# A change to a kernel

A Trainium2 kernel in raw Bass. Each change is traced through the code before it is run; then its result is given, and at the end why.

## The inputs

From the reference program:

~~~python
D_MODEL = 1024
BATCH = 1
SEQ = 256
DEPTH = 2
CHUNK = 64
N_MIXERS = 2
DA_HEADS = 8
DA_HEAD_DIM = 64
DA_V_DIM = 2 * DA_HEAD_DIM
DA_PROJ = 3 * DA_HEADS * 2 * DA_HEAD_DIM
Q_BLOCK = 128
GLA_HEADS = 4
GLA_KEY_WIDTH = D_MODEL // 2
GLA_VAL_WIDTH = D_MODEL
GLA_DK = GLA_KEY_WIDTH // GLA_HEADS
GLA_DV = GLA_VAL_WIDTH // GLA_HEADS
GLA_PROJ = 2 * GLA_KEY_WIDTH + 2 * GLA_VAL_WIDTH
GLA_GATE_RANK = 16
GLA_TAU = 16.0
FFN_DIM = 2816
N_EXPERTS = 8
TOP_K = 2
EXPERT_DIM = 3584
EXPERT_BLOCK = 256
NORM_EPS = 1e-6
kernel_name = "hybrid_diffattn_gla_moe_adaln_encoder"
_drawn_inputs = setup_inputs
def setup_inputs(seed: int = 0) -> dict:
    key = jax.random.key(seed)
    ks = iter(jax.random.split(key, 40))
    n_a = (DEPTH + 1) // 2
    n_b = DEPTH // 2
    D = D_MODEL
    def nrm(shape, scale):
        return jax.random.normal(next(ks), shape, jnp.float32) * scale
    def gain(shape):
        return 1.0 + nrm(shape, 0.05)
    return {
        "x": nrm((BATCH, SEQ, D), 1.0),
        "c": nrm((BATCH, D), 1.0),
        "ada_w": nrm((DEPTH, D, 6 * D), D ** -0.5),
        "ada_b": nrm((DEPTH, 6 * D), 0.02),
        "norm1_g": gain((DEPTH, D)),
        "norm2_g": gain((DEPTH, D)),
        "da_w_in": nrm((n_a, D, DA_PROJ), D ** -0.5),
        "da_q_gain": gain((n_a, 2, DA_HEAD_DIM)),
        "da_k_gain": gain((n_a, 2, DA_HEAD_DIM)),
        "da_lam_q1": nrm((n_a, DA_HEAD_DIM), 0.1),
        "da_lam_k1": nrm((n_a, DA_HEAD_DIM), 0.1),
        "da_lam_q2": nrm((n_a, DA_HEAD_DIM), 0.1),
        "da_lam_k2": nrm((n_a, DA_HEAD_DIM), 0.1),
        "da_subln_g": gain((n_a, DA_V_DIM)),
        "da_w_out": nrm((n_a, DA_HEADS * DA_V_DIM, D), (DA_HEADS * DA_V_DIM) ** -0.5),
        "gla_w_in": nrm((n_b, D, GLA_PROJ), D ** -0.5),
        "gla_w_a1": nrm((n_b, D, GLA_GATE_RANK), D ** -0.5),
        "gla_w_a2": nrm((n_b, GLA_GATE_RANK, GLA_KEY_WIDTH), GLA_GATE_RANK ** -0.5),
        "gla_b_a": nrm((n_b, GLA_KEY_WIDTH), 0.1),
        "gla_out_g": gain((n_b, GLA_DV)),
        "gla_w_out": nrm((n_b, GLA_VAL_WIDTH, D), GLA_VAL_WIDTH ** -0.5),
        "ffn_w1": nrm((n_a, D, FFN_DIM), D ** -0.5),
        "ffn_w3": nrm((n_a, D, FFN_DIM), D ** -0.5),
        "ffn_w2": nrm((n_a, FFN_DIM, D), FFN_DIM ** -0.5),
        "moe_router": nrm((n_b, D, N_EXPERTS), D ** -0.5),
        "moe_w1": nrm((n_b, N_EXPERTS, D, EXPERT_DIM), D ** -0.5),
        "moe_w3": nrm((n_b, N_EXPERTS, D, EXPERT_DIM), D ** -0.5),
        "moe_w2": nrm((n_b, N_EXPERTS, EXPERT_DIM, D), EXPERT_DIM ** -0.5),
    }
def setup_inputs(seed=0):
    import zlib
    import numpy as np
    out = dict(_drawn_inputs(seed))
    spreads = {}
    factors = {'da_k_gain': 3.006, 'da_lam_q1': 6.995, 'da_lam_k1': 8.0}
    for name, (base, spread) in spreads.items():
        noise = np.random.default_rng([zlib.crc32(name.encode()), seed]).standard_normal(out[name].shape)
        drawn = base * np.exp(spread * noise) if base else spread * noise
        out[name] = __import__('jax').numpy.asarray(drawn.astype(out[name].dtype))
    for name, factor in factors.items():
        out[name] = (out[name] * factor).astype(out[name].dtype)
    return out
~~~

## The kernel

This version passes the check below. Parts that the changes do not touch are left out, as marked.

~~~python
import math
from contextlib import ExitStack
import concourse.bass as bass
from concourse import mybir
ALU = mybir.AluOpType
ACT = mybir.ActivationFunctionType
AX_X = mybir.AxisListType.X
F32 = mybir.dt.float32
F32R = mybir.dt.float32r
I32 = mybir.dt.int32
P = 128
D = 1024
S = 256
TT = S // P
KT = D // P
# ... lines 16 to 27 left out
NE = 8
EF = 3584
FW = 512
FPC = FW // P
ECW = [1024, 1024, 1024, 512]
ECH = len(ECW)
EHALF = EF // FW
NCH = (FFN + FW - 1) // FW
HIDDEN = -1e30
SLOTS = 6
SLOT = KT * FW
# ... lines 39 to 45 stand in the diff
DEPTH = 6
EAHEAD = DEPTH - 1
BASE = "ABAABCBB"
KINDS = BASE + "A" * OVER
# ... lines 50 to 56 stand in the diff
MID_BANKS = {"A": (7, 6), "C": (7, 4)}
WIDE_TURNS = ((2, 3), (0, 1), (1, 7), (0, 1))
def stream_before_experts():
    ada = iter([("ada0", i) for i in range(4, 12)] + [("ada1", i) for i in range(12)])
    order = [("ada0", 2), ("ada0", 0), ("in0", 0), ("in0", 2), ("ada0", 3), ("ada0", 1)]
# ... lines 62 to 69 left out
    for i in range(6):
        order += [("in1", i)]
        if i < 2:
            order += [next(ada)]
    return order + [("out1", i) for i in range(2)]
# ... lines 75 to 80 stand in the diff
    for c in range(ECH):
        if kind == "C":
# ... lines 83 to 100 stand in the diff
    index = {key: i for i, key in enumerate(order)}
    PRE = len(order)
# ... lines 103 to 112 stand in the diff
        if f < NCH:
            for j in range(min(FPC, FT - f * FPC)):
                fpieces += [("w1", f, j), ("w3", f, j)]
# ... lines 116 to 118 left out
    FQ = len(fpieces)
    NQ = 12
    last_slot = {kind: {(what, c): i for i, (what, c, part) in enumerate(orders[kind])} for kind in orders}
    first_slot = {kind: {(what, c): i for i, (what, c, part) in reversed(list(enumerate(orders[kind])))} for kind in orders}
    g_last = {g: PPC * i + PPC - 1 for g, i in last_slot["A"].items()}
# ... lines 124 to 130 stand in the diff
    PT_AT = {"A": g_last["w3", 0] + 5, "C": g_last["w3", 2] + 5}
    XPT_AT = PT_AT["C"] + 3
    GAIN_AT = g_last["w3", 1] + 5
# ... lines 134 to 141 left out
    GROUPS = [(0,), (1, 2), (3,), (4, 5), (6,), (7,)] + [(NE + o,) for o in range(OVER)]
# ... lines 143 to 162 left out
    with ExitStack() as ctx:
        def sb(name, shape, dt=F32):
            return ctx.enter_context(nc.sbuf_tensor(name, shape, dt))
        def sem(name):
            return ctx.enter_context(nc.semaphore(name))
        with ExitStack() as of_mixers:
            def sb_mixer(name, shape):
                return of_mixers.enter_context(nc.sbuf_tensor(name, shape, F32))
# ... lines 171 to 178 left out
        with ExitStack() as of_first:
            h0_hi = of_first.enter_context(nc.sbuf_tensor("h0_hi", [P, KT, S], F32R))
            of_first.enter_context(nc.sbuf_tensor("under_keys", [P, 2 * KT, S], F32))
            h0_lo = of_first.enter_context(nc.sbuf_tensor("h0_lo", [P, KT, S], F32R))
            of_first.enter_context(nc.sbuf_tensor("under_maps", [P, KT * S + P + S + 1024], F32))
# ... lines 184 to 205 left out
        ident = sb("ident", [P, P])
        ones = sb("ones", [P, P])
        slot_no = sb("slot_no", [P, P])
# ... lines 209 to 221 left out
        with ExitStack() as of_work:
            work = of_work.enter_context(nc.sbuf_tensor("work", [P, 2, 2048], F32))
# ... lines 224 to 233 left out
        gate_o = sb("gate_o", [P, TT, OVER])
        pos_o = sb("pos_o", [P, TT, OVER])
        plan = sb("plan", [P, 2, NE])
# ... lines 237 to 244 stand in the diff
            sq = of_trunk.enter_context(nc.sbuf_tensor("sq", [P, KT, S], F32))
            par = of_trunk.enter_context(nc.sbuf_tensor("par", [P, NPAR], F32))
# ... lines 247 to 253 stand in the diff
        X_BANKS = (4, 5, 7, 4)
        H_BANKS = (2, 3, 4, 5)
        psum = [ctx.enter_context(nc.psum_tensor(f"bank{i}", [P, 512], F32)) for i in range(8)]
# ... lines 257 to 358 left out
        slot_left = sem("slot_left")
# ... lines 360 to 366 left out
        s_gg = sem("s_gg")
        s_gge = sem("s_gge")
        s_esl = sem("s_esl")
        s_ea = sem("s_ea")
        s_et = sem("s_et")
        s_hdh = sem("s_hdh")
# ... lines 373 to 389 left out
        s_scb = sem("s_scb")
# ... lines 391 to 433 left out
        silu_e = work[:, 0, 1024:2048].rearrange("p (b n) -> p b n", b=2)
        y_raw = work[:, 0, 1024:2048]
        before, lower_e = work[:, 1, 0:P], earlier_e.rearrange("p (e o) -> p e o", e=NE)
        diag = work[:, 1, 512:1536].rearrange("p (k c) -> p k c", k=KT)
# ... lines 438 to 444 stand in the diff
        hid_1 = [w[:, :, :, :].rearrange("p c b n -> p c (b n)") for w in (hid_hi, hid_lo)]
        beside = (beside_x, beside_out, beside_w, beside_lo)
# ... lines 447 to 454 left out
        def qk_tiles(f):
            buf = (bufA, bufB)[f // 2 % 2]
            first = 4 * (f // 4) + 2 * (f % 2)
# ... lines 458 to 468 left out
        def source(key):
# ... lines 470 to 483 left out
            return chunk_in(t["ffn_" + kind][0], i * FW, n), KT, n
        def slot_view(i, k, n):
            return ring[:, i % SLOTS, 0:k * n].rearrange("p (k n) -> p k n", k=k)
# ... lines 487 to 492 stand in the diff
            n, c0 = ECW[c], 1024 * c
            k = FPC // 2 if n == 1024 else FPC
            w = t["moe_" + what].rearrange("e (j k p) n -> j e p k n", p=P, k=k)
# ... lines 496 to 546 left out
        def hi_piece(Q):
            pair, one = divmod((Q - FQ) % DEPTH, 2)
            return (hi_first, hi_second, hi_third)[pair][:, one, :]
        def lo_piece(Q):
# ... lines 551 to 559 stand in the diff
            return turn_no(m) - (m in MIDS) if m < NE else m - 1
        def down_bank(m):
            return 7 if m in MIDS.values() else 2
        def places_bank(m):
            return 1 if m in MIDS.values() else 7
        def pieces_end(m, end):
            k = next((k for k, segment in enumerate(RUN) if segment[0] == m and segment[2] == end), len(RUN) - 1)
            if m < NE and k + 1 < len(RUN) and KINDS[RUN[k + 1][0]] != "B":
                m, first, end = RUN[k + 1]
            return piece_no(m, PPC * end - 1)
        def places_tile(m, tt):
            return mid_places[:, tt, :] if m in MIDS.values() else Pm[:, tt, columns_of(m)]
        def home(n):
            at = HOMES[n % len(HOMES)]
            return (PRE + at // 2) % SLOTS, at % 2, at - HALVES
        def half_view(n, k, width):
            r, h, further = home(n)
            tile = beside[further] if further >= 0 else ring[:, r, h * 2 * SUB:(h + 1) * 2 * SUB]
            return tile[:, 0:k * width].rearrange("p (k n) -> p k n", k=k)
        def raw_piece(m, q, j):
            i, p = divmod(q, PPC)
            return half_view(half_no(m, i, p // 2), 2, SUB)[:, p % 2, j * PART:(j + 1) * PART]
        def group_of(m):
            return next(g for g, group in enumerate(GROUPS) if m in group)
# ... lines 584 to 590 stand in the diff
        def columns_in(g):
            return sum(CAPS[KINDS[m]] for m in GROUPS[g])
        def is_mid(g):
            return GROUPS[g][0] in MIDS.values()
# ... lines 595 to 612 left out
        def slots_done(m, i):
            return left_no(m, i, 1)
        def turned_columns(j):
            first = j // 2 * 2 * P + j % 2
# ... lines 617 to 622 stand in the diff
            r, h, further = home(n)
            return landed_beside[further] if further >= 0 else (landed, landed_second)[h][r]
        def wait_half(eng, n):
            r, h, further = home(n)
            before = len(range(r, PRE, SLOTS)) if further < 0 and h == 0 else 0
# ... lines 628 to 634 stand in the diff
                eng.wait_ge(slot_left, left_no(m, i, h))
        def load_expert_half(eng, e, kind, i, h, n):
            src = expert_half(e, kind, i, h)
            eng.dma_start(half_view(n, src.shape[1], src.shape[2]), src).then_inc(arrived(n), 16)
        block = ctx.enter_context(nc.Block())
        @block.sync
        def _(sp):
            sp.dma_start(x_rows, t["x"][0].rearrange("(t p) d -> p t d", p=P)).then_inc(s_xin, 16)
            def wait_used(key):
                kind, f = key
                if key in by_columns:
                    sp.wait_ge(s_row, by_columns.index(key) + 1)
# ... lines 647 to 650 left out
                elif key in gkeys:
                    sp.wait_ge(g_lo, 4 * gkeys.index(key) + 4)
                else:
                    sp.wait_ge(s_fill, 2 * proj_rank[key])
            def load(i, key):
                if i >= SLOTS:
                    wait_used(order[i - SLOTS])
# ... lines 658 to 740 left out
        def _(pe):
# ... lines 742 to 1272 left out
            def gather(g, low):
                h = h_lo if low else h_hi
# ... lines 1275 to 1281 stand in the diff
                elif low:
                    pe.wait_ge(s_gh, g + 1)
                per = KT // len(banks)
                for k in range(KT):
                    if low and g == 0 and k == KT // 2:
                        last.then_inc(s_gt_half, 1)
                        pe.wait_ge(s_htl, 4)
                    for tt in range(TT):
                        last = mm(psum[banks[k // per]][:, k % per * n:(k % per + 1) * n],
                                  h[:, tt, k * P:(k + 1) * P], mid_places[:, tt, :] if is_mid(g) else Pm[:, tt, 0:n],
                                  start=(tt == 0), stop=(tt == TT - 1))
                last.then_inc(s_gt, 1)
            def spread(m, host, these=range(4)):
                kind, banks = KINDS[m], SPREAD_BANKS[host]
                done = 4 * out_no(m)
                pe.wait_ge(s_eye, out_no(m) + 1)
                for n in these:
                    tt, half = divmod(n, 2)
                    out, tokens = psum[banks[n]][:, :], slice(tt * P, (tt + 1) * P)
                    rows, own = slice(half * HALF, (half + 1) * HALF), slice(half * 512, (half + 1) * 512)
                    if banks[n] in banks[0:n]:
                        pe.wait_ge(s_scb, done + banks.index(banks[n]) + 1)
# ... lines 1304 to 1319 left out
            def slots_turned(m):
                if m < NE:
                    pe.wait_ge(s_gs, min(m, 1) + 1)
                if KINDS[m] == "C":
                    pe.wait_ge(s_hdl, chunk_no(m, 2) + 1)
                own = [places_tile(m, tt) for tt in range(TT)]
# ... lines 1326 to 1332 stand in the diff
                    if width < P:
                        for tt in range(TT):
                            mm(out[rows, tt * P:(tt + 1) * P], own[tt].bitcast(F32), ident[:], start=True, stop=True)
                    for tt in range(TT):
                        last = mm(out[rows, S:S + 1], own[tt].bitcast(F32), gates_of(m, tt), start=(tt == 0),
                                  stop=(tt == TT - 1))
                return last
            def further_slots_turned(m):
                pe.wait_ge(s_gge, turn_no(m) + 1)
                copies_turned(psum[7], m, [Pm[:, tt, further_columns_of(m)] for tt in range(TT)], XT).then_inc(s_ggx, 1)
            def further_up(m, c, part):
                at = [half_no(m, orders["C"].index((what, c, part)), 0) for what in ("w1", "w3")]
                wait_half(pe, at[1])
                wait_half(pe, at[1] + 1)
                if part == 0:
                    if c:
                        pe.wait_ge(s_xr, c)
                    else:
                        pe.wait_ge(s_hdh, chunk_no(m, c))
                        pe.wait_ge(s_gl, group_of(m) + 1)
                    if c == 2:
                        pe.wait_ge(s_scb, 4 * out_no(MIDS[m]) + 1)
                n, width = (FPC, ECW[c]) if parts_of(c) == 2 else (KT, ECW[c])
                hw = own_width(c)
# ... lines 1357 to 1362 left out
                last.then_inc(slot_left, 1)
            def further_down(m, c, part):
                at = half_no(m, orders["C"].index(("w2", c, part)), 0)
# ... lines 1366 to 1375 left out
            def further_turned(m, c):
                pe.wait_ge(s_xr, c + 1)
                bank = psum[6 if c else 5]
# ... lines 1379 to 1381 left out
            def expert(m, first_slot=0, end_slot=PER, hosted=None):
                kind = KINDS[m]
                begin = PPC * first_slot
                for q in range(begin, PPC * end_slot):
                    i, p = divmod(q, PPC)
                    what, c, part = orders[kind][i]
# ... lines 1388 to 1413 left out
                    for j in range(PIECE_PARTS):
                        Q = piece_no(m, q, j)
                        pe.wait_ge(lo_done, Q + 1)
                        whi, wlo = hi_piece(Q), lo_piece(Q)
                        if what == "w2":
# ... lines 1419 to 1422 left out
                            first, end = c == 0 and f == 0, c == ECH - 1 and f == FPC - 1
                        else:
# ... lines 1425 to 1428 left out
                            first, end = k == 0, k == KT - 1
# ... lines 1430 to 1449 left out
                    if q in TURN_AT:
                        turn = TURN_AT[q]
                        pe.wait_ge(s_ea, chunk_no(m, turn) + 1)
                        if turn:
                            pe.wait_ge(s_hdl, chunk_no(m, turn))
                        elif m:
                            pe.wait_ge(s_scb, 4 * outs_before(m))
                        banks = (4, 5) if kind == "A" else WIDE_TURNS[turn]
# ... lines 1458 to 1477 left out
                    if q == GATHER_AT and m in group_in:
                        if kind == "C":
                            pe.wait_ge(s_hdl, chunk_no(m, ECH - 1) + 1)
                            pe.wait_ge(s_xh, ECH)
# ... lines 1482 to 1485 left out
                    if q == MID_GATHER_AT and m in MIDS:
                        gather(mid_group_in[m], False)
# ... lines 1488 to 1494 stand in the diff
                        if what == "w1" and c == 0:
                            pe.wait_ge(s_gl, group_of(m) + 1)
                        elif what == "w1":
                            pe.wait_ge(s_esl, chunk_no(m, c))
# ... lines 1499 to 1539 stand in the diff
                        slots_turned(m)
            def spread_end():
                keep_pace(1, 5)
                pe.wait_ge(s_eye_end, 1)
                for half in range(2):
                    pe.wait_ge(s_yt_end, half + 1)
                    rows = slice(half * HALF, (half + 1) * HALF)
# ... lines 1547 to 1560 left out
            for m, first, end in RUN:
                if KINDS[m] == "B":
# ... lines 1563 to 1569 stand in the diff
            with pe.If(more[0] == 2):
                overflow(0)
# ... lines 1572 to 1578 left out
        def _(act):
# ... lines 1580 to 1585 left out
            def rows(dst, r0, src, n):
# ... lines 1587 to 1902 left out
            def round_head(g):
                act.wait_ge(s_of, g + 1)
                at = o_place(2 * g)
# ... lines 1906 to 1934 left out
            def split_to(Q_end, Q_last):
                while tiles_done[0] <= min(Q_end, Q_last):
                    Q = tiles_done[0]
# ... lines 1938 to 1942 left out
                    A(hi_piece(Q), raw_piece(SPLITS[r], q, j), ACT.Copy).then_inc(hi_done, 1)
# ... lines 1944 to 1955 left out
            for n in range(4):
                act.wait_ge(s_xt2, n + 1)
                tt, half = divmod(n, 2)
                A(x_acc[:, tt, half * 512:(half + 1) * 512], psum[X_BANKS[n]][:, :], ACT.Copy).then_inc(s_xa, 1)
            shift(3)
            act.wait_ge(s_lgr, 1)
            A(logits, psum[6][:, 0:S], ACT.Copy).then_inc(s_lge, 1)
            for n in range(4):
                act.wait_ge(s_ht, n + 1)
                tt, half = divmod(n, 2)
                A(h_hi[:, tt, half * 512:(half + 1) * 512], psum[H_BANKS[n]][:, :], ACT.Copy).then_inc(s_hth, 1)
            act.wait_ge(s_lgm, 1)
            A(rt[:, 4, :], rt[:, 4, :], ACT.Exp).then_inc(s_lge, 1)
            link(A(small[:, 1, 15:16], ones[:, 0:1], ACT.Silu))
            def gathered(g):
                act.wait_ge(s_gt, 2 * g + 1)
                for n in range(0 if is_mid(g) else 4 if is_wide(g) else 2):
# ... lines 1973 to 1975 left out
                    for m in GROUPS[g]:
                        own = xb[:, 2 * n:2 * n + 2, :] if KINDS[m] == "B" else tokens_of(tokens_hi, m, n)
                        last = A(own, gathered_bank(g, n)[:, :, columns_of(m)], ACT.Copy)
                        if KINDS[m] == "C":
# ... lines 1980 to 1986 stand in the diff
                act.wait_ge(s_gge, turn_no(m) + 1)
                if KINDS[m] == "B":
# ... lines 1989 to 1997 left out
            def take_slots(m):
                act.wait_ge(s_gg, turn_no(m) + 1)
                bank = psum[places_bank(m)]
                A(PmT[:, :], bank[:, 0:S], ACT.Copy)
                A(gcol[:, 0:1], bank[:, S:S + 1], ACT.Copy).then_inc(s_gge, 1)
# ... lines 2003 to 2007 left out
            def expert(m, first_slot=0, end_slot=PER, hosted=None, over=None):
# ... lines 2009 to 2011 left out
                for q in range(begin, PPC * end_slot):
# ... lines 2013 to 2016 left out
                    if q in SILU_AT[kind]:
# ... lines 2018 to 2026 left out
                        if kind == "C":
                            act.wait_ge(slot_left, slots_done(m, last_slot["C"]["w1", c]))
                            if c:
                                act.wait_ge(s_xtr, c)
                            A(xraw[:, 0:own_width(c)], psum[4][:, 0:own_width(c)], ACT.Copy).then_inc(s_xr, 1)
                    if q - 1 in TURN_AT:
                        turn = TURN_AT[q - 1]
                        banks = (4, 5) if kind == "A" else WIDE_TURNS[turn]
                        act.wait_ge(s_et, chunk_no(m, turn) + 1)
                        for b in range(parts_of(turn)):
                            last = A(hid_1[0][:, turn % 2, b * 512:(b + 1) * 512], psum[banks[b]][:, :], ACT.Copy)
                        last.then_inc(s_hdh, 1)
                        if kind == "C":
                            act.wait_ge(s_xtr, turn + 1)
                            js = own_width(turn) // P
                            turned = psum[6 if turn else 5][:, 0:js * P].rearrange("p (j n) -> p j n", j=js)
                            A(hidx[:, turn % 2, 0:js, :], turned[:, :, 0:2 * XT], ACT.Silu).then_inc(s_xs, 1)
                    if q == PT_AT[kind] + 1:
                        take_slots(m)
                    if q == XPT_AT + 1 and kind == "C":
                        act.wait_ge(s_ggx, 1)
                        A(PmTX[:, :], psum[7][:, 0:S], ACT.Copy)
                        A(gcol[:, 1:2], psum[7][:, S:S + 1], ACT.Copy).then_inc(s_ggxe, 1)
# ... lines 2050 to 2060 left out
            more, over = [], []
            def light(m, hosted):
# ... lines 2063 to 2074 stand in the diff
                        act.wait_ge(s_ovf, 1)
                        for o in range(OVER):
                            more.append(act.value_load(ovi[0:1, NE + o:NE + o + 1], min_val=1, max_val=2))
                            over.append(act.value_load(ovi[0:1, NE + OVER + o:NE + OVER + o + 1], min_val=0, max_val=NE - 1))
            def overflow(o):
# ... lines 2080 to 2085 left out
                act.wait_ge(s_scb, 4 * out_no(m) + 4)
# ... lines 2087 to 2095 left out
            for m, first, end in RUN:
                if KINDS[m] == "B":
# ... lines 2098 to 2104 stand in the diff
                    overflow(1)
                    with act.If(more[2] == 2):
# ... lines 2107 to 2111 left out
        def _(dve):
# ... lines 2113 to 2159 left out
            def mod_third(l, third):
                dve.wait_ge(s_modp, 6 * l + third + 1)
                m = mod[:, l, 8 * third:8 * third + 8]
                banks = TURN_BANKS.get(6 * l + third, (6, 7))
# ... lines 2164 to 2505 left out
            def low_head(g):
                dve.wait_ge(s_oh, g + 1)
                at = o_place(2 * g)
# ... lines 2509 to 2560 left out
            def dispatch(m):
                for tt in range(TT):
                    if m == 0:
                        place = pos_e[:, tt, 0:1]
                    elif m < NE:
# ... lines 2566 to 2572 stand in the diff
                                               ALU.is_equal)
                if m == GROUPS[group_of(m)][-1]:
# ... lines 2575 to 2616 left out
            def places_of_tokens():
# ... lines 2618 to 2625 left out
                wide = KINDS.index("C")
                link(v.tensor_scalar(pos_x[:, :], pos_m[:, :, wide:wide + 1].rearrange("p t o -> p (t o)"), float(-P), None,
# ... lines 2628 to 2634 stand in the diff
                link(v.tensor_tensor(over_m, over_m, caps, ALU.is_gt))
                link(v.tensor_tensor(cmp_a[:, 0], lower_e, across(over_m), ALU.mult))
# ... lines 2637 to 2645 left out
                v.tensor_copy(ovi[:, NE:NE + 2 * OVER], rt[:, 3, 0:2 * OVER]).then_inc(s_ovf, 1)
# ... lines 2647 to 2655 left out
            def split_to(Q_end, Q_last):
                while tiles_done[0] <= min(Q_end, Q_last):
                    Q = tiles_done[0]
# ... lines 2659 to 2664 left out
            def gathered(g):
# ... lines 2666 to 2669 left out
                for n in range(0 if is_mid(g) else 4 if is_wide(g) else 2):
# ... lines 2671 to 2677 left out
                    for m in GROUPS[g]:
# ... lines 2679 to 2683 left out
                        if KINDS[m] == "C":
                            own = xc[:, 2 * n:2 * n + 2, :]
# ... lines 2686 to 2699 stand in the diff
                    own = slice(half * 512, (half + 1) * 512)
                    if KINDS[m] == "B":
# ... lines 2702 to 2718 left out
            def take_spread(m, host, n):
                tt, half = divmod(n, 2)
                dst = x_acc[:, tt, half * 512:(half + 1) * 512]
                if n == 0 and m:
                    dve.wait_ge(s_scb, 4 * out_no(m))
# ... lines 2724 to 2726 left out
                v.tensor_tensor(dst, dst, psum[SPREAD_BANKS[host][n]][:, :], ALU.add).then_inc(s_scb, 1)
            def out_end():
                def scaled(half):
                    scaled_half(y_raw[:, 0:512], 2, half).then_inc(s_yt_end, 1)
                def add(half, tt):
                    dve.wait_ge(s_sct_end, 2 * half + tt + 1)
                    dst = x_acc[:, tt, half * 512:(half + 1) * 512]
# ... lines 2734 to 2740 stand in the diff
                for half in range(2):
                    for tt in range(TT):
                        add(half, tt)
            def expert(m, first_slot=0, end_slot=PER, hosted=None):
# ... lines 2745 to 2749 left out
                for q in range(begin, PPC * end_slot):
# ... lines 2751 to 2760 left out
                    if q in PROD_AT:
                        c = PROD_AT[q]
                        dve.wait_ge(s_esl, chunk_no(m, c) + 1)
# ... lines 2764 to 2766 left out
                        last.then_inc(s_ea, 1)
                    if q - 1 in TURN_AT:
                        turn = TURN_AT[q - 1]
                        banks = (4, 5) if kind == "A" else WIDE_TURNS[turn]
                        dve.wait_ge(s_hdh, chunk_no(m, turn) + 1)
# ... lines 2772 to 2776 left out
                        if kind == "C":
                            dve.wait_ge(s_xs, turn + 1)
                            js = own_width(turn) // P
                            turned = psum[6 if turn else 5][:, 0:js * P].rearrange("p (j n) -> p j n", j=js)
                            own = hidx[:, turn % 2, 0:js, :]
                            v.tensor_tensor(own, own, turned[:, :, 2 * XT:4 * XT], ALU.mult).then_inc(s_xh, 1)
# ... lines 2783 to 2788 left out
                    if q == DISPATCH_AT[kind] and m in group_in:
                        dve.wait_ge(s_gg, turn_no(m) + 1)
# ... lines 2791 to 2799 left out
            def light(m, hosted):
                if hosted is not None:
                    raw_out(hosted)
                    low_out(hosted)
                    for n in range(4):
                        take_spread(hosted, "B", n)
# ... lines 2806 to 2816 stand in the diff
                        dve.wait_ge(s_ovf, 1)
                        for o in range(OVER):
                            more.append(dve.value_load(ovi[0:1, NE + o:NE + o + 1], min_val=1, max_val=2))
            def overflow(o):
                m = NE + o
                dve.wait_ge(s_gg, m)
# ... lines 2823 to 2828 left out
                for n in range(4):
# ... lines 2830 to 2832 left out
                    v.tensor_tensor(dst, dst, psum[2 + n][:, :], ALU.add).then_inc(s_scb, 1)
                dve.wait_ge(s_scb, 4 * out_no(m) + 4)
# ... lines 2835 to 2837 left out
            for m, first, end in RUN:
                if KINDS[m] == "B":
# ... lines 2840 to 2846 stand in the diff
                with dve.If(more[1] == 2):
# ... lines 2848 to 2872 left out
~~~

## The check

Each version is built for the chip and then run in the instruction-level simulator with its race detector on. The run must end, and the outputs must be finite and agree with the reference within bounds. A version can fail by a data race, a semaphore race, a deadlock, NaN or inf, wrong values, a read of memory that it has not written, or a refusal by the build. The simulator fills memory that was never written with NaN and refuses most reads of bytes that still belong to an earlier tile. The race detector takes semaphore waits and drains, with what follows from them, as order. Queue order serves between TensorE's matmuls and transposes, except in the row-tile case below; on another engine it does not order a compute instruction's write after an earlier compute instruction's read, whatever the distance. It also counts as data races, when nothing orders them, two engines on one PSUM bank and 32-partition quadrant, reads included; two matmuls from different row tiles of one tiling mode into one bank and quadrant; and two Pool instructions in which different Q7 cores both read or both write the same 16 partitions, the cores being counted from each operand's start partition. A wait on an engine's compute instruction covers its earlier compute instructions. Most reads of SBUF or PSUM bytes last written under another tensor's name are refused, padding included.

## Change 1, to the kernel above

~~~diff
--- before.py
+++ after.py
@@ -39,7 +39,7 @@
 SUB = 1024
 PPC = SLOT // SUB
 PIECES = 5
-OVER = 4
+OVER = 6
 AHEAD = PIECES - 1
 PART = 512
 PIECE_PARTS = SUB // PART
@@ -50,7 +50,9 @@
 PLACES = (NE - 1, 3, 1, 2, 4, 0, 5, 6)
 HALF = 64
 XT = 32
-CAPS = {"A": P, "B": HALF, "C": P + XT}
+CAPS = {"A": P, "B": XT, "C": P + XT}
+LCW = (2048, 1536)
+LCH = len(LCW)
 MIDS = {5: 6}
 CUT = 12
 SPREAD_BANKS = {"A": (2, 3, 4, 5), "B": (1, 3, 5, 7), "C": (2, 3, 5, 2), "between": (4, 6, 7, 7)}
@@ -75,6 +77,9 @@
 def parts_of(c):
     return ECW[c] // FW
 def stream_of_expert(kind):
+    if kind == "B":
+        order = [(what, c, part) for c in range(LCH) for what in ("w1", "w3") for part in range(KT // 2)]
+        return order + [("w2", 0, part) for part in range(EF // (4 * P))]
     order = []
     def down(c):
         return [("w2", c, part) for part in range(parts_of(c))]
@@ -83,18 +88,16 @@
             order += [(what, c, part) for part in range(parts_of(c)) for what in ("w1", "w3")]
         else:
             order += [(what, c, part) for what in ("w1", "w3") for part in range(parts_of(c))]
-        if kind == "B" and c:
-            order += down(c - 1)
-        if kind != "B" and c % 2:
+        if c % 2:
             order += down(c - 1) + down(c)
-    return order + down(ECH - 1) if kind == "B" else order
+    return order
 def run_of_passes(per):
     run = []
     for m in range(NE):
         if m in MIDS:
-            run += [(m, 0, CUT), (MIDS[m], 0, per), (m, CUT, per)]
+            run += [(m, 0, CUT), (MIDS[m], 0, per[KINDS[MIDS[m]]]), (m, CUT, per[KINDS[m]])]
         elif m not in MIDS.values():
-            run += [(m, 0, per)]
+            run += [(m, 0, per[KINDS[m]])]
     return run
 def build(nc, t):
     order = stream_before_experts()
@@ -103,10 +106,12 @@
     orders = {kind: stream_of_expert(kind) for kind in CAPS}
     PER = len(orders["A"])
     EQ = PER * PPC
-    RUN = run_of_passes(PER)
+    LPER = len(orders["B"])
+    ends = {kind: len(orders[kind]) for kind in orders}
+    RUN = run_of_passes(ends)
     STREAM = [(m, i) for m, first, end in RUN for i in range(first, end)]
     stream_no = {key: n for n, key in enumerate(STREAM)}
-    finished = [m for m, first, end in RUN if end == PER]
+    finished = [m for m, first, end in RUN if end == ends[KINDS[m]]]
     CHUNKS = [(m, orders[KINDS[m]][i][1]) for m, i in STREAM if orders[KINDS[m]][i][0] == "w3" and orders[KINDS[m]][i][2] == 0]
     fpieces = []
     for f in range(NCH + 1):
@@ -124,7 +129,7 @@
     SILU_AT = {kind: {PPC * last_slot[kind]["w1", c] + PPC: c for c in range(ECH)} for kind in "AC"}
     PROD_AT = {g_last["w3", c]: c for c in range(ECH)}
     TURN_AT = {g_last["w3", c] + (2 if c else 4): c for c in range(ECH)}
-    LIGHT_TURN = {last_slot["B"]["w3", c] + 1: c for c in range(ECH)}
+    LIGHT_TURN = {last_slot["B"]["w3", c] + 1: c for c in range(LCH)}
     LIGHT_PT = 6
     SPREAD_AT = 7
     SUMS_AT = {SPREAD_AT + 1 + 2 * n: n for n in range(4)}
@@ -237,8 +242,8 @@
         with ExitStack() as of_ranks:
             ranks_of = of_ranks.enter_context(nc.sbuf_tensor("ranks_of", [P, TT, NE * NE], F32))
         members_of, earlier_e = [ranks_of[:, tt, :] for tt in range(TT)]
-        mid_places = sb("mid_places", [P, TT, HALF], F32R)
-        rt = sb("rt", [P, 9, TT * NE])
+        mid_places = sb("mid_places", [P, TT, XT], F32R)
+        rt = sb("rt", [P, 12, TT * NE])
         PmT = sb("PmT", [P, S], F32R)
         with ExitStack() as of_trunk:
             xT = of_trunk.enter_context(nc.sbuf_tensor("xT", [P, KT, S], F32))
@@ -247,7 +252,7 @@
             tri = of_trunk.enter_context(nc.sbuf_tensor("tri", [P, P], F32))
         h_lo = sb("h_lo", [P, TT, D], F32R)
         h_hi = sb("h_hi", [P, TT, D], F32R)
-        Pm = sb("Pm", [P, TT, 2 * P], F32R)
+        Pm = sb("Pm", [P, TT, P + 2 * XT], F32R)
         QK_FILLS = (0, 2, 1, 3, 4, 6, 5, 7)
         TURN_BANKS = {2: (2, 3), 3: (2, 3), 4: (4, 5), 9: (4, 5)}
         ROW_BANKS = (4, 5, 4, 5)
@@ -438,7 +443,7 @@
         hidb = work[:, 1, 0:1024].rearrange("p (b n) -> p b n", b=2)
         xraw = work[:, 1, 0:512]
         hidx = work[:, 1, 512:1024].rearrange("p (b j n) -> p b j n", b=2, j=4)
-        xb = work[:, 1, 1024:1536].rearrange("p (k n) -> p k n", k=KT)
+        xb = work[:, 1, 1024:1280].rearrange("p (k n) -> p k n", k=KT)
         xc = work[:, 1, 1536:1792].rearrange("p (k n) -> p k n", k=KT)
         y_rawx = work[:, 1, 512:1024]
         places_end = work[:, 1, 2048 - S:2048]
@@ -487,6 +492,9 @@
         def expert_half(e, kind, i, h):
             what, c, part = orders[kind][i]
             own = slice(e, e + 1) if isinstance(e, int) else bass.ds(e, 1)
+            if kind == "B" and what != "w2":
+                w = t["moe_" + what].rearrange("e (k p) n -> k e p n", p=P)
+                return w[2 * part + h, own, :, LCW[0] * c:LCW[0] * c + LCW[c]].rearrange("o p n -> p o n")
             if what == "w2":
                 w = t["moe_w2"].rearrange("e (s h p k) n -> s h e p (k n)", h=2, p=P, k=2)
                 return w[2 * c + part, h, own, :, :].rearrange("o p m -> p o m")
@@ -551,9 +559,9 @@
             pair, one = divmod((Q - FQ) % DEPTH, 2)
             return (lo_first, lo_second, lo_third)[pair][:, one, :]
         def half_no(m, i, h):
-            return 2 * (stream_no[m, i] if m < NE else m * PER + i) + h
+            return 2 * (stream_no[m, i] if m < NE else len(STREAM) + (m - NE) * PER + i) + h
         def chunk_no(m, c):
-            return CHUNKS.index((m, c)) if m < NE else ECH * m + c
+            return CHUNKS.index((m, c)) if m < NE else len(CHUNKS) + ECH * (m - NE) + c
         def turn_no(m):
             return finished.index(m) if m < NE else m
         def outs_before(m):
@@ -584,7 +592,7 @@
         def columns_of(m):
             group = GROUPS[group_of(m)]
             first = 0 if m == group[0] else CAPS[KINDS[group[0]]]
-            return slice(first, first + (HALF if KINDS[m] == "B" else P))
+            return slice(first, first + (XT if KINDS[m] == "B" else P))
         def further_columns_of(m):
             first = columns_of(m).stop
             return slice(first, first + XT)
@@ -617,6 +625,8 @@
             return slice(first, first + 2 * P - 1, 2)
         def own_width(c):
             return ECW[c] // 2
+        def columns_up(c):
+            return LCW[c] // FW
         def wait_landed(eng, i):
             eng.wait_ge(landed[i % SLOTS], 16 * (i // SLOTS + 1))
         def arrived(n):
@@ -628,7 +638,7 @@
             eng.wait_ge(arrived(n), 16 * (before + n // len(HOMES) + 1))
         def wait_left(eng, n):
             pair, h = divmod(n - len(HOMES), 2)
-            m, i = STREAM[pair] if pair < len(STREAM) else divmod(pair, PER)
+            m, i = STREAM[pair] if pair < len(STREAM) else divmod(pair - len(STREAM) + NE * PER, PER)
             if KINDS[m] != "B":
                 eng.wait_ge(lo_done, piece_no(m, PPC * i + 2 * h + 1) + 1)
             if KINDS[m] != "A":
@@ -1275,7 +1285,7 @@
                 banks = (0, 1, 6, 7) if is_wide(g) else (6, 7) if low else (0, 1)
                 n = columns_in(g) if is_wide(g) else P
                 if is_mid(g):
-                    banks, n = MID_BANKS[KINDS[GROUPS[g][0] - 1]][low:low + 1], HALF
+                    banks, n = MID_BANKS[KINDS[GROUPS[g][0] - 1]][low:low + 1], XT
                 pe.wait_ge(s_P, g + 1)
                 if low and g == 0:
                     pe.wait_ge(s_htl, 2)
@@ -1326,7 +1336,7 @@
                 if KINDS[m] != "B":
                     for tt in range(TT):
                         nc.tensor.transpose(psum[7][:, tt * P:(tt + 1) * P], own[tt].bitcast(F32), ident[:])
-                copies_turned(psum[places_bank(m)], m, own, HALF if KINDS[m] == "B" else P).then_inc(s_gg, 1)
+                copies_turned(psum[places_bank(m)], m, own, XT if KINDS[m] == "B" else P).then_inc(s_gg, 1)
             def copies_turned(out, m, own, width):
                 for row in range(0, P, width):
                     rows = slice(row, row + width)
@@ -1488,7 +1498,7 @@
                     if q == MID_LOW_AT and m in MIDS:
                         gather(mid_group_in[m], True)
             def light(m, hosted):
-                for i in range(PER):
+                for i in range(LPER):
                     at = half_no(m, i, 0)
                     what, c, part = orders["B"][i]
                     if part == 0:
@@ -1499,41 +1509,40 @@
                         elif what == "w3":
                             pe.wait_ge(s_ea, chunk_no(m, c))
                         else:
-                            if c == 0:
-                                pe.wait_ge(s_scb, 4 * outs_before(m))
-                            pe.wait_ge(s_hdh, chunk_no(m, c) + 1)
-                    if what == "w2":
-                        for p in range(PPC):
-                            w = half_view(at + p // 2, 2, D)[:, p % 2, :]
-                            if p % 2 == 0:
-                                wait_half(pe, at + p // 2)
-                            h, j = (part, p) if parts_of(c) == 2 else divmod(p, 2)
-                            x = hidb[:, c % 2, j * P + h * HALF:j * P + (h + 1) * HALF]
-                            for half in range(2):
-                                last = mm(psum[down_bank(m)][half * HALF:(half + 1) * HALF, :], x, w[:, half * 512:(half + 1) * 512],
-                                          start=(c == 0 and part == 0 and p == 0), stop=(c == ECH - 1 and p == PPC - 1))
-                            if p % 2:
-                                last.then_inc(slot_left, 1)
-                    else:
-                        n, hw = FPC if parts_of(c) == 2 else KT, own_width(c)
-                        for kk in range(n):
-                            k = 4 * part + kk
-                            w = half_view(at + kk // (n // 2), n // 2, ECW[c])[:, kk % (n // 2), :]
-                            if kk % (n // 2) == 0:
-                                wait_half(pe, at + kk // (n // 2))
-                            for h in range(2):
-                                last = mm(psum[0 if what == "w1" else 6][h * HALF:(h + 1) * HALF, 0:hw], xb[:, k, :],
-                                          w[:, h * hw:(h + 1) * hw], start=(k == 0), stop=(k == KT - 1))
-                            if (kk + 1) % (n // 2) == 0:
-                                last.then_inc(slot_left, 1)
+                            pe.wait_ge(s_scb, 4 * outs_before(m))
+                            pe.wait_ge(s_hdh, chunk_no(m, 0) + 1)
+                    for h in range(2):
+                        wait_half(pe, at + h)
+                        if what == "w2":
+                            block = 2 * part + h
+                            of, g, pair = block // 8, block % 8 // 2, block % 2
+                            if block == 8:
+                                pe.wait_ge(s_hdh, chunk_no(m, 1) + 1)
+                            w = half_view(at + h, 2, D)
+                            for row in range(2):
+                                j = 2 * pair + row
+                                x = hidb[:, of, j * P + g * XT:j * P + (g + 1) * XT]
+                                for half in range(2):
+                                    rows = slice((2 * half + row) * XT, (2 * half + row + 1) * XT)
+                                    last = mm(psum[down_bank(m)][rows, :], x, w[:, row, half * 512:(half + 1) * 512],
+                                              start=(block == 0), stop=(block == 2 * EF // (4 * P) - 1))
+                        else:
+                            k = 2 * part + h
+                            w = half_view(at + h, 1, LCW[c])
+                            for g in range(columns_up(c)):
+                                last = mm(psum[0 if what == "w1" else 6][g * XT:(g + 1) * XT, :], xb[:, k, :],
+                                          w[:, 0, g * FW:(g + 1) * FW], start=(k == 0), stop=(k == KT - 1))
+                        last.then_inc(slot_left, 1)
                     if i == 1 and hosted is not None:
                         spread(hosted, "B")
                     if i in LIGHT_TURN:
                         turn = LIGHT_TURN[i]
                         pe.wait_ge(s_ea, chunk_no(m, turn) + 1)
                         pe.wait_ge(s_hdh, chunk_no(m, turn))
-                        for j in range(own_width(turn) // P):
-                            last = nc.tensor.transpose(psum[4][:, j * P:(j + 1) * P], silu_e[:, 0, turned_columns(j)], ident[:])
+                        rows = XT * columns_up(turn)
+                        for j in range(FPC):
+                            last = nc.tensor.transpose(psum[4][:, j * P:j * P + rows], silu_e[0:rows, 0, turned_columns(j)],
+                                                       ident[0:rows, 0:rows])
                         last.then_inc(s_et, 1)
                     if i == LIGHT_PT:
                         pe.wait_ge(s_scb, 4 * outs_before(m))
@@ -1563,7 +1572,7 @@
                     light(m, hosted)
                 else:
                     expert(m, first, end, hosted)
-                hosted = m if end == PER else None
+                hosted = m if end == ends[KINDS[m]] else None
             pe.wait_ge(s_ovf, 1)
             more = [pe.value_load(ovi[0:1, NE + o:NE + o + 1], min_val=1, max_val=2) for o in range(OVER)]
             spread_end()
@@ -1980,7 +1989,7 @@
                             last = A(xc[:, 2 * n:2 * n + 2, :], gathered_bank(g, n)[:, :, further_columns_of(m)], ACT.Copy)
                 if is_mid(g):
                     bank = psum[MID_BANKS[KINDS[GROUPS[g][0] - 1]][0]]
-                    last = A(xb, bank[:, :].rearrange("p (k n) -> p k n", k=KT), ACT.Copy)
+                    last = A(xb, bank[:, 0:KT * XT].rearrange("p (k n) -> p k n", k=KT), ACT.Copy)
                 last.then_inc(s_gh, 1)
             def high_out(m):
                 act.wait_ge(s_yt, out_no(m) + 1)
@@ -2063,12 +2072,14 @@
                 if hosted is not None:
                     high_out(hosted)
                     act.wait_ge(s_eye, out_no(hosted) + 1)
-                for c in range(ECH):
+                for c in range(LCH):
+                    rows = XT * columns_up(c)
                     act.wait_ge(slot_left, slots_done(m, last_slot["B"]["w1", c]))
                     act.wait_ge(s_et, chunk_no(m, c))
-                    A(silu_e[:, 0, 0:own_width(c)], psum[0][:, 0:own_width(c)], ACT.Silu).then_inc(s_esl, 1)
+                    A(silu_e[0:rows, 0, :], psum[0][0:rows, :], ACT.Silu).then_inc(s_esl, 1)
                     act.wait_ge(s_et, chunk_no(m, c) + 1)
-                    A(hidb[:, c % 2, 0:own_width(c)], psum[4][:, 0:own_width(c)], ACT.Copy).then_inc(s_hdh, 1)
+                    turned = psum[4][:, :].rearrange("p (j n) -> p j n", j=FPC)[:, :, 0:rows]
+                    A(hidb[:, c, :].rearrange("p (j n) -> p j n", j=FPC)[:, :, 0:rows], turned, ACT.Copy).then_inc(s_hdh, 1)
                     if c == 0:
                         take_slots(m)
                     if c == 0 and m == MORE_IN:
@@ -2098,7 +2109,7 @@
                     light(m, hosted)
                 else:
                     expert(m, first, end, hosted)
-                hosted = m if end == PER else None
+                hosted = m if end == ends[KINDS[m]] else None
             with act.If(more[0] == 2):
                 overflow(0)
                 with act.If(more[1] == 2):
@@ -2566,7 +2577,7 @@
                         place = pos_m[:, tt, m:m + 1]
                     else:
                         place = pos_o[:, tt, m - NE:m - NE + 1]
-                    last = v.tensor_scalar(places_tile(m, tt), slot_no[:, 0:HALF if KINDS[m] == "B" else P], place, None,
+                    last = v.tensor_scalar(places_tile(m, tt), slot_no[:, 0:XT if KINDS[m] == "B" else P], place, None,
                                            ALU.is_equal)
                     if KINDS[m] == "C":
                         last = v.tensor_scalar(Pm[:, tt, further_columns_of(m)], slot_no[:, 0:XT], pos_x[:, tt:tt + 1], None,
@@ -2628,7 +2639,7 @@
                                      ALU.add))
             def overflow_table():
                 over_m, earlier = rt[:, 5, 0:NE], rt[:, 5, NE:2 * NE]
-                is_o = rt[:, 1:3, :].rearrange("p a b -> p (a b)")[:, 0:OVER * NE].rearrange("p (o e) -> p o e", o=OVER)
+                is_o = rt[:, 9:12, :].rearrange("p a b -> p (a b)")[:, 0:OVER * NE].rearrange("p (o e) -> p o e", o=OVER)
                 beyond = rt[:, 4, :].rearrange("p (t m) -> p t m", t=TT)
                 link(v.tensor_tensor(cmp_a[:, 0], member, across(counts), ALU.mult))
                 link(v.tensor_reduce(over_m, cmp_a[:, 0], AX_X, ALU.add))
@@ -2686,14 +2697,14 @@
                             last = v.tensor_tensor(own, own, gathered_bank(g, n)[:, :, further_columns_of(m)], ALU.add)
                 if is_mid(g):
                     bank = psum[MID_BANKS[KINDS[GROUPS[g][0] - 1]][1]]
-                    last = v.tensor_tensor(xb, xb, bank[:, :].rearrange("p (k n) -> p k n", k=KT), ALU.add)
+                    last = v.tensor_tensor(xb, xb, bank[:, 0:KT * XT].rearrange("p (k n) -> p k n", k=KT), ALU.add)
                 last.then_inc(s_gl, 1)
             def scaled_half(dst, bank, half):
                 rows = slice(half * HALF, (half + 1) * HALF)
                 return v.tensor_tensor(dst[rows, :], psum[bank][rows, :], g2bc[rows, half * 512:(half + 1) * 512], ALU.mult)
             def raw_out(m):
                 if KINDS[m] != "A":
-                    dve.wait_ge(slot_left, slots_done(m, PER - 1))
+                    dve.wait_ge(slot_left, slots_done(m, ends[KINDS[m]] - 1))
                 if KINDS[m] != "B":
                     dve.wait_ge(w_free, PIECES + piece_no(m, EQ - 1) + 1)
                 for half in range(2):
@@ -2734,7 +2745,7 @@
                     v.tensor_tensor(dst, dst, psum[4 - 4 * half + tt][:, :], ALU.add).then_inc(s_add_end, 1)
                 dve.wait_ge(s_gge, NE)
                 v.tensor_scalar(places_end, PmT[:, :].bitcast(F32), gcol[:, 0:1], None, ALU.mult).then_inc(s_eye_end, 1)
-                dve.wait_ge(slot_left, slots_done(NE - 1, PER - 1))
+                dve.wait_ge(slot_left, slots_done(NE - 1, LPER - 1))
                 dve.wait_ge(s_scb, 4 * (NE - 1))
                 scaled(0)
                 scaled(1)
@@ -2806,11 +2817,12 @@
                 if m == 1:
                     dve.wait_ge(s_eye, 1)
                     overflow_table()
-                for c in range(ECH):
-                    own = silu_e[:, 0, 0:own_width(c)]
+                for c in range(LCH):
+                    rows = XT * columns_up(c)
+                    own = silu_e[0:rows, 0, :]
                     dve.wait_ge(s_esl, chunk_no(m, c) + 1)
                     dve.wait_ge(slot_left, slots_done(m, last_slot["B"]["w3", c]))
-                    v.tensor_tensor(own, own, psum[6][:, 0:own_width(c)], ALU.mult).then_inc(s_ea, 1)
+                    v.tensor_tensor(own, own, psum[6][0:rows, :], ALU.mult).then_inc(s_ea, 1)
                     dve.wait_ge(s_hdh, chunk_no(m, c) + 1)
                     dve.sem_inc(s_hdl, 1)
                     if c == 0 and m == MORE_IN:
@@ -2840,7 +2852,7 @@
                     light(m, hosted)
                 else:
                     expert(m, first, end, hosted)
-                hosted = m if end == PER else None
+                hosted = m if end == ends[KINDS[m]] else None
             out_end()
             with dve.If(more[0] == 2):
                 overflow(0)
~~~

### Trace

1. Hunks in order.
 - Constants: `OVER` 4→6, `CAPS["B"]` 64→32, new `LCW`, `LCH`.
 - `stream_of_expert("B")`: own order. `run_of_passes(per)`: an end per kind.
 - `LPER`, `ends`, `RUN`, `finished`, `LIGHT_TURN`.
 - SBUF: `mid_places` width 64→32, `rt` 9→12 rows, `Pm` width 256→192, `xb` 512→256 columns.
 - `expert_half`, `half_no`, `chunk_no`, `columns_of`, `columns_up`, `wait_left`: indices.
 - PE: `gather` width, `slots_turned` copies, `light` (banks 0, 4, 6 and the down bank).
 - ACT: `gathered`, `light`. DVE: `dispatch`, `is_o` moved to `rt[:, 9:12]`, `gathered`, `raw_out`, `out_end`, `light`. `hosted` on three engines.

2. Stream of B: w1 c0 is slots 0-3, w3 c0 4-7, w1 c1 8-11, w3 c1 12-15, w2 16-22, so `LPER` is 23. Kind A has 7+7+7 = 21 slots. `LIGHT_TURN` is {8: 0, 16: 1}. `half_no` for m ≥ 8 is 2(len(STREAM)+(m-8)·21+i)+h. `wait_left` inverts it: pair-len(STREAM)+168, divided by 21, gives m=8, i=0 for the first overflow pair. The indices agree.

3. Loads: a w1 half is k = 2·part+h, shape [128, 1, 2048] for c=0 and [128, 1, 1536] for c=1. A home half is 2·SUB = 2048 elements, so both fit. `xb[:, k, :]` holds features k·128+p, which matches `"e (k p) n -> k e p n"`. Each half ends with one `slot_left` increment, two per slot, as the old loop gave.

4. Up matmuls: M=32 at partitions 0, 32, 64, 96 for c=0 and the first three for c=1, one bank, N=512. The Trainium skill states that column tiles may share a bank on disjoint partitions, and `start` clears per bank and written quadrant. The four groups therefore do not clear each other's bits.

5. Do the transposed hidden columns match w2? Group g, turn j, partition p hold column 2048c+512g+256(j//2)+2p+j%2. w2 block b, partition p, row r hold 256b+2p+r, with `of=b//8`, `g=b%8//2`, `j=2(b%2)+r`. Block 0 gives j=0,1; block 7 gives g=3, j=2,3; block 13 gives c=1, g=2, column 3328+2p+r. All agree. The last block is 2·3584/512-1 = 13, matching `stop`.

6. Down output: rows (2·half+row)·32. Rows 0-31 and 32-63 hold two partial sums of half 0. Does anything add them? `copies_turned` with width 32 writes four copies of the turned places and the gate. `spread` contracts 64 rows per half, so both partials enter one contraction and are summed. Closed.

7. Waits in `light`: w2 starts after `s_hdh` of chunk 0. Slot 16 runs blocks 0 and 1, then transposes chunk 1. Block 8, at slot 20, waits `chunk_no(m, 1) + 1`. ACT waits `s_et`, copies bank 4 and increments `s_hdh`. For chunk 1 `rows` is 96: the transpose reads `silu_e[0:96]` and the copy takes columns 0:96 of each 128, so no unwritten column is read. No cycle appears.

8. Gather: the mid group has one bank, eight k of 32 columns, 256 in all; ACT and DVE read `bank[:, 0:KT * XT]`. Group (4, 5) takes 32+160 = 192 columns, and 2·192 = 384 fit a bank. `Pm` of 192 covers `further_columns_of(5)` = 160:192. Group (7,) multiplies its own 32 columns, all of them fresh. Closed.

9. OVER=6: `is_o` needs 48 elements, and `rt[:, 9:12]` has 3·16 = 48. `rt[:, 3, 0:12]` fits 16. The shown nests test `more[0]`, `more[1]`, `more[2]` by hand. On PE seven unprinted lines follow `overflow(0)`, room for levels 1 to 3 and a decorator. Passes 4 and 5 thus seem never to run; this matters only if the routing needs more than four, which the lines do not show.

10. SBUF placement: `ranks_of` is [P, 2, 64] F32 = 512 bytes inside `of_ranks`, which closes at once, so its bytes are given out again. The next tensor was `mid_places` [P, 2, 64] = 512 bytes, exactly over it. Now `mid_places` is 2·32·4 = 256 bytes, so the following `rt` starts 256 bytes into the old `ranks_of`. `earlier_e = ranks_of[:, 1, :]` is bytes 256 to 511. `rt` rows are 64 bytes, so rows 0 to 3 lie exactly on `earlier_e`.

11. Are the two live together? `lower_e` is `earlier_e.rearrange(...)`, and `overflow_table` reads it: `v.tensor_tensor(cmp_a[:, 0], lower_e, across(over_m), ALU.mult)`. That runs in `light` at m=1, after routing. `mid_places` is written only for expert 6, hosted in expert 5, so the old overlay was harmless. `rt` is instead the routing scratch (`rt[:, 4, :]` in the Exp, `rt[:, 3, ...]` and `rt[:, 5, ...]` in the table), in use before and during that read.

12. The routing lines that write rows 0 to 3, and those that fill `earlier_e`, are left out. A mask written before routing's use of those rows would be read at m=1 from bytes last written under the name `rt`, which the check refuses. A mask written between would make later reads of those rows foreign. Only a routing that finishes with rows 0 to 3 before the mask is written escapes. `members_of`, bytes 0 to 255, stays under `mid_places` and is unharmed.

13. Sum after the shift: `mid_places` plus `rt` falls from 512+576 = 1088 to 256+768 = 1024 bytes and `Pm` shrinks by 512, so space is not the limit.

14. Weighing: the stream, layout and waits close. The overlay of `rt` on `earlier_e` is fixed by placement and met on every schedule, in or before `overflow_table`. The missing overflow levels would matter later and depend on data. The forecast is a refused read of bytes holding another tensor's data, with doubt left by the unprinted routing order.

Verdict before the run: it reads memory that it has not written, or goes out of bounds (chance of passing: 25 in 100).

### Result

The version read memory that it had not written, or went out of bounds.

~~~text
RuntimeError: Attempt to read data for sbuf tensor ranks_of (id: 65) accessed memory that's potentially conflicting with
  - rt (line 170, 
~~~

## Trying a fix

Steps 10 to 12 found this: `ranks_of` (id 65) is read where `rt` holds its upper 256 bytes; line 170 belongs to `rt`, and the message stops there. Those bytes need a reserved, unwritten tensor before `rt`, leaving the narrower `mid_places` and all twelve rows intact.

~~~diff
--- before.py
+++ after.py
@@ -244,4 +244,5 @@
         members_of, earlier_e = [ranks_of[:, tt, :] for tt in range(TT)]
         mid_places = sb("mid_places", [P, TT, XT], F32R)
+        sb("under_ranks", [P, TT * NE * NE - TT * XT])
         rt = sb("rt", [P, 12, TT * NE])
         PmT = sb("PmT", [P, S], F32R)
~~~

The new tensor takes 64 floats, so `mid_places` and it cover the 512 bytes of `ranks_of` and `rt` begins behind them. Nothing writes it, and `mid_places` waits for expert 6 as before. The three tensors take 1280 bytes against 1088, while `Pm` gives back 512, so space likely holds. A passing run is somewhat likelier than not; shifted later tensors, left-out lines of the overflow passes, or a race in the new `light` could still show. Chance of passing: 62 in 100.

The patched version passed the check.

The run confirms that reserving the rest of the 512 bytes removes the refused read, and nothing else failed behind it; the patched version was not run on a chip. It cures the fault by placement: no wait is added and no part of the change is given up, at the price of 256 unused bytes per partition. The left-out lines of the overflow passes, which the forecast left open, raised nothing on these inputs.

## Why change 1 failed

The rule comes from the check: most reads of SBUF or PSUM bytes last written under another tensor's name are refused. Before the change the mask was protected by size and by order: `mid_places` with `HALF` took 512 bytes and covered `ranks_of` exactly, and it is written only for expert 6, long after the mask's last printed read. The refused read is likely one of `lower_e`; the lines that fill the mask and write `rt` rows 0 to 3 are left out.

A chip has no name check: by the check's rule the bytes were last written through `rt`, so it would read scratch as the ordering mask. Whether an output would change is not run.

The trace in hindsight. Steps 10 to 12 decided it, and they hold: 512 bytes against 256, with `rt` rows 0 to 3 on `earlier_e`.

Step 10 rested on the allocator giving the freed bytes to the next tensor; the result supports it. Step 12 rested on the left-out routing order; the result excludes the escape it allowed. Step 9's possibly missing overflow levels, counted from unprinted lines, are untouched by the patch, and the patched version passed, so they did not matter on the check's inputs. Step 13's total of 1024 bytes becomes 1280 in the patched version, and the build took it.

To carry over. When the sizes or the order of the tensors declared after an early-closed allocation change, recompute which of them now lie on the freed bytes and whether any view of the freed tensor is still read after one of them is written there.
